# A change to a kernel

A Trainium2 kernel in raw Bass. Each change is traced through the code before it is run; then its result is given, and at the end why.

## The inputs

From the reference program:

~~~python
D_MODEL = 1024
BATCH = 1
SEQ = 1024
DEPTH = 1
CHUNK = 64
Q_BLOCK = 128
MEM_LEN = 256
EPS = 1e-6
MLA_HEADS = 4
MLA_Q_RANK = 256
MLA_KV_RANK = 128
MLA_NOPE = 64
MLA_ROPE = 32
MLA_V = 128
ROPE_THETA = 10000.0
FOX_HEADS = 4
FOX_DIM = 64
CHK_HEADS = 4
CHK_DIM = 64
CHK_LEFT = 8
BAND = (CHK_LEFT + 1) * CHUNK
REL_MAX = 128
REL_SIZE = (CHUNK - 1) + REL_MAX + 1
A_WIDTH = MLA_HEADS * MLA_V
B_WIDTH = FOX_HEADS * FOX_DIM
C_WIDTH = CHK_HEADS * CHK_DIM
MIX_WIDTH = A_WIDTH + B_WIDTH + C_WIDTH
IN_SIZES = (MLA_Q_RANK, MLA_KV_RANK, MLA_ROPE,
            B_WIDTH, B_WIDTH, B_WIDTH, FOX_HEADS,
            C_WIDTH, C_WIDTH, C_WIDTH)
IN_WIDTH = sum(IN_SIZES)
IN_SPLIT_POINTS = tuple(int(v) for v in np.cumsum(IN_SIZES)[:-1])
CROSS_HEADS = 4
CROSS_DIM = 128
CROSS_WIDTH = CROSS_HEADS * CROSS_DIM
FFN_HIDDEN = ((-(-(8 * D_MODEL) // 3) + 255) // 256) * 256
DEPTH_2 = 2
N_A = DEPTH_2 // 2
N_B = DEPTH_2 - N_A
EXPAND = 2
A_WIDTH_2 = EXPAND * D_MODEL
def setup_inputs(seed=0):
    out = dict(first_inputs(seed))
    for name, value in second_inputs(seed + 1).items():
        if name != "x":
            out[name + "_2"] = value
    return out
def setup_inputs(seed=0):
    import zlib
    import numpy as np
    out = dict(_drawn_inputs(seed))
    spreads = {}
    factors = {'norm_cross': 8.0,
     'norm_mem': 8.0,
     'norm_g_2': 4.283,
     'ada_b_2': 3.867,
     'a_scale_2': 3.146,
     'kv_norm_g_2': 8.0,
     'kv_ada_b_2': 8.0,
     'b_sinks_2': 50.548,
     'rel_bias_2': 3.385}
    for name, (base, spread) in spreads.items():
        noise = np.random.default_rng([zlib.crc32(name.encode()), seed]).standard_normal(out[name].shape)
        drawn = base * np.exp(spread * noise) if base else spread * noise
        out[name] = jnp.asarray(drawn.astype(out[name].dtype))
    for name, factor in factors.items():
        out[name] = (out[name] * factor).astype(out[name].dtype)
    return out
~~~

## The kernel

This version passes the check below. Parts that the changes do not touch are left out, as marked.

~~~python
from contextlib import ExitStack
import numpy as np
import concourse.bass as bass
from concourse import mybir
F32 = mybir.dt.float32
F32R = mybir.dt.float32r
BF16 = mybir.dt.bfloat16
ALU = mybir.AluOpType
ACT = mybir.ActivationFunctionType
AX = mybir.AxisListType
P = 128
D = 1024
T = 1024
NK = D // P
HALF = 512
QT = T // P
# ... lines 17 to 21 left out
HD = 64
# ... lines 23 to 29 left out
SWA_HEADS = 16
# ... lines 31 to 59 left out
C_ID, C_ONE, C_CNT, C_EPS = 0, P, 2 * P, 2 * P + 64
# ... lines 61 to 63 left out
def build(nc, dram, out):
    ctx = ExitStack()
    with ctx:
# ... lines 67 to 77 left out
        sink_row = sb("sink_row", [P, SWA_HEADS])
# ... lines 79 to 81 left out
        cact = sb("cact", [P, 8])
# ... lines 83 to 87 left out
        ident, ones = cf[:, C_ID:C_ID + P], cf[:, C_ONE:C_ONE + P]
# ... lines 89 to 98 left out
        h_hi, h_lo = sb("h_hi", [P, NK, T], F32R), sb("h_lo", [P, NK, T], F32R)
        mraw, kv_hi, kv_lo = shared([("mraw", [P, 6, T], F32), ("kv_hi", [P, T], F32R), ("kv_lo", [P, T], F32R)])
        swa_bias, p3, pt3 = shared([("swa_bias", [P, SWA_HEADS, 2 * P], F32), ("p3", [P, 4, 2 * P], F32),
# ... lines 102 to 129 left out
        (swa_q, swa_z, swa_k, swa_v, osb3, gtmp) = shared([
            ("swa_q", [P, NK, T], F32), ("swa_z", [P, NK, T], F32), ("swa_k", [P, 2, T], F32),
# ... lines 132 to 135 left out
        ps = ctx.enter_context(nc.psum_tensor("ps", [P, 8 * HALF], F32))
        def bank(b, n=HALF, at=0):
            return ps[:, b * HALF + at:b * HALF + at + n]
        def pair(p):
            return ps[:, 2 * p * HALF:2 * (p + 1) * HALF]
        chk_vec_d = nc.dram_tensor("chk_vec_d", [HEADS, P, CHK_VEC], F32, kind="Internal").ap()
        swa_vec_d = nc.dram_tensor("swa_vec_d", [SWA_HEADS, P, SWA_VEC], F32, kind="Internal").ap()
# ... lines 143 to 146 left out
        strip_done = [sem(f"strip_done{q}") for q in range(2)]
# ... lines 148 to 174 left out
        kv_k, kv_vt, kv_turned, kv_v, bin_q, bin_z = (sem(n) for n in (
            "kv_k", "kv_vt", "kv_turned", "kv_v", "bin_q", "bin_z"))
# ... lines 177 to 180 left out
        def need(eng, semaphore, value):
            if not isinstance(value, int) or value > 0:
                eng.wait_ge(semaphore, value)
        def strip_split(eng, s, i=0, per=0):
            eng.wait_ge(split_ready[s % 2], s // 2 + 1 + (per // 2) * i)
        def strip_through(eng, s, i=0, per=0):
            eng.wait_ge(strip_done[s % 2], s // 2 + 1 + (per // 2) * i)
# ... lines 188 to 228 left out
        def norm_rstd_ready(eng, n):
            eng.wait_ge(n["sem"]["rstd"], n["done"] + 1)
        def split_plan(order, src, hi, lo, gain, shift=None, norm=None, tmp=None):
            p = dict(order=order, at={k: i for i, k in enumerate(order)}, src=src, hi=hi, lo=lo, gain=gain, shift=shift, norm=norm,
# ... lines 233 to 236 left out
        def split_high(act, p, k):
            i = p["at"][k]
            if p["norm"]:
                act.wait_ge(norm_scaled, p["scaled"] + i + 1)
                src = p["tmp"][:, i % 2, :]
                if p["shift"] is None:
                    ins = act.copy(p["hi"](k), src)
                else:
                    ins = act.activation(p["hi"](k), src, ACT.Identity, bias=p["shift"](k))
            else:
                ins = act.activation(p["hi"](k), p["src"](k), ACT.Copy, scale=p["gain"](k))
# ... lines 248 to 253 left out
        def split_low(dve, p, k):
            i = p["at"][k]
            dve.wait_ge(norm_hi, p["split"] + i + 1)
            hi = rows(p["hi"](k))
            if p["norm"]:
                dve.scalar_tensor_tensor(out=p["lo"](k), in0=p["tmp"][:, i % 2, :], scalar=p["shift"](k), in1=hi,
                                         op0=ALU.add, op1=ALU.subtract).then_inc(norm_lo, 1)
            else:
                dve.scalar_tensor_tensor(out=p["lo"](k), in0=p["src"](k), scalar=p["gain"](k), in1=hi,
# ... lines 263 to 269 left out
        def split_there(eng, p, k=None):
            eng.wait_ge(norm_lo, p["split"] + (len(p["order"]) if k is None else p["at"][k] + 1))
        x_tile = lambda k: xT[:, k, :]
        h_hi_tile, h_lo_tile = (lambda k: h_hi[:, k, :]), (lambda k: h_lo[:, k, :])
        in_order = list(range(NK))
# ... lines 275 to 297 left out
        sp_q = split_plan(in_order, x_tile, h_hi_tile, h_lo_tile, lambda k: gmod[:, 1, k:k + 1],
                          lambda k: adav[:, 24 + k:25 + k], n_kv, tmp5)
        def product(pe, acc, slot, pieces, width=T, before=None, free=None, start=True, stop=True):
            spans = [(a, min(a + HALF, width)) for a in range(0, width, HALF)]
            for j, (w, hi, lo) in enumerate(pieces):
                if before:
                    before(j)
                first, last = start and j == 0, stop and j == len(pieces) - 1
                w_hi, w_lo = split_hi[:, slot, w, :], split_lo[:, slot, w, :]
                for a, b in spans:
                    pe.matmul(acc[:, a:b], w_hi, hi[:, a:b], start=first, stop=False)
                    pe.matmul(acc[:, a:b], w_hi, lo[:, a:b], start=False, stop=False)
                for a, b in spans:
                    mm = pe.matmul(acc[:, a:b], w_lo, hi[:, a:b], start=False, stop=last)
                if free and j < len(pieces) - 1:
                    mm.then_inc(free, 1)
            return mm
        def product_values(pe, accs, slot, kk, hi, lo, first, last):
            w_hi = split_hi[:, slot, 4 * kk:4 * kk + 4, :].rearrange("p a n -> p (a n)")
            w_lo = split_lo[:, slot, 4 * kk:4 * kk + 4, :].rearrange("p a n -> p (a n)")
            for t, acc in enumerate(accs):
                tok = slice(t * P, (t + 1) * P)
                pe.matmul(acc, hi[:, tok], w_hi, start=first, stop=False)
                pe.matmul(acc, hi[:, tok], w_lo, start=False, stop=False)
                mm = pe.matmul(acc, lo[:, tok], w_hi, start=False, stop=last)
            return mm
        def h_pieces(order=range(NK)):
            return [(k, h_hi[:, k, :], h_lo[:, k, :]) for k in order]
        all_h = h_pieces()
        def as_split(pe, p):
            return lambda j: split_there(pe, p, p["order"][j])
        def attention_plan(name, units, per_group, ahead, probs, pt, finish):
# ... lines 330 to 339 left out
            a["slot"], a["before"], ends, at = {}, {}, [], 0
            for u, unit in enumerate(units):
# ... lines 342 to 345 left out
                a["before"][u] = gone[-1] if gone else None
# ... lines 347 to 367 left out
        def batch_copied(eng, a, b):
            kind, n, _ = a["batches"][b]
            if kind == "group":
                eng.wait_ge(a["o_mid"], n)
            else:
                eng.wait_ge(a["copied_" + kind], n)
        def unit_scores(a, u):
            return bank(a["slot"][u], a["units"][u]["n"])
# ... lines 376 to 378 left out
        def attention_pe(pe, a, ready=None):
            units, per = a["units"], a["per"]
            def scores(u):
                unit, old = units[u], a["before"][u]
# ... lines 383 to 386 left out
                elif old is not None:
                    pe.wait_ge(a["max_ready"], old + 1)
                at = unit_scores(a, u)
                for group in unit["scores"]:
                    for j, (q, k, lo, hi) in enumerate(group):
                        mm = pe.matmul(at[:, lo:hi], q, k, start=j == 0, stop=j == len(group) - 1)
                mm.then_inc(a["scored"], 1)
            def turn(u):
                pe.wait_ge(a["exp_done"], u + 1)
                probs = unit_probs(a, u)
                for b, w, b0, nb in a["of_unit"][u]:
                    if b >= 2:
                        batch_copied(pe, a, b - 2)
                    for j in range(nb):
                        mm = pe.transpose(bank(4 + b % 2, P, j * P), probs[:, (b0 + j) * P:(b0 + j + 1) * P], ident)
                    mm.then_inc(a["turned"], 1)
            def weigh(u):
                unit, g = units[u], u // per
                o = bank(6 + g % 2, unit["dv"], (u % per) * unit["dv"])
# ... lines 406 to 414 left out
            def turn_group(g):
# ... lines 416 to 419 left out
                for j in range(4):
                    mm = pe.transpose(bank(4 + b % 2, P, j * P), src[:, j * P:(j + 1) * P], ident)
# ... lines 422 to 431 left out
        def attention_dve(dve, a, link):
            units, per = a["units"], a["per"]
            def maximum(u):
                unit, old = units[u], a["before"][u]
# ... lines 436 to 451 left out
            def copy(u):
                for b, w, b0, nb in a["of_unit"][u]:
                    if a["batches"][b][0] == "dve":
                        dve.wait_ge(a["turned"], w + 1)
                        need(dve, a["weighted"], w - 3)
                        dve.tensor_copy(a["pt"][:, w % 4, 0:nb * P], bank(4 + b % 2, nb * P)).then_inc(a["copied_dve"], 1)
# ... lines 458 to 470 left out
            def normalise(g):
# ... lines 472 to 475 left out
                o = bank(6 + g % 2, per * dv).rearrange("p (h d) -> p h d", d=dv)
# ... lines 477 to 481 left out
            def finish_group(g):
                f = a["finish"]
                src = bank(4 + a["of_group"][g] % 2)
                dve.wait_ge(a["o_turned"], g + 1)
                turned = src.rearrange("p (f q) -> p f q", q=P)
                if f["gate"] is None:
                    dve.wait_ge(a["o_hi"], g + 1)
                    dve.tensor_tensor(f["lo"](g), turned, rows(f["hi"](g)), ALU.subtract).then_inc(a["o_mid"], 1)
                else:
                    need(dve, a["o_lo"], g)
                    dve.tensor_tensor(gtmp[:, :].rearrange("p (f q) -> p f q", q=P), turned, f["gate"](g), ALU.mult)\
                       .then_inc(a["o_mid"], 1)
            def split_gated(g):
                f = a["finish"]
                dve.wait_ge(a["o_hi"], g + 1)
                dve.tensor_tensor(f["lo"](g), gtmp[:, :].rearrange("p (f q) -> p f q", q=P), rows(f["hi"](g)),
                                  ALU.subtract).then_inc(a["o_lo"], 1)
            gated_outputs = a["finish"] and a["finish"]["gate"] is not None
            lag = a["lag"]
            for u in a["steps"]:
# ... lines 502 to 510 left out
                elif 0 <= u < len(units):
# ... lines 512 to 522 left out
        def attention_act(act, a):
            units, per = a["units"], a["per"]
            def exponential(u):
                unit, old = units[u], a["before"][u]
# ... lines 527 to 530 left out
                act.activation(p, unit_scores(a, u) if unit["bias"] is None else p, ACT.Exp,
                               bias=negmax[:, u:u + 1], accum_out=rowsum[:, u:u + 1]).then_inc(a["exp_done"], 1)
            def copy(u):
                for b, w, b0, nb in a["of_unit"][u]:
                    if a["batches"][b][0] == "act":
                        act.wait_ge(a["turned"], w + 1)
                        need(act, a["weighted"], w - 3)
                        act.copy(a["pt"][:, w % 4, 0:nb * P], bank(4 + b % 2, nb * P)).then_inc(a["copied_act"], 1)
            def sink(g):
                u0, u1 = g * per, (g + 1) * per
                act.wait_ge(a["sink_arg"], g + 1)
                act.activation(rowmax[:, u0:u1], rinv[:, u0:u1], ACT.Exp).then_inc(a["sink_exp"], 1)
            def finish_group(g):
                f = a["finish"]
                if f["gate"] is None:
                    act.wait_ge(a["o_turned"], g + 1)
                    src = bank(4 + a["of_group"][g] % 2).rearrange("p (f q) -> p f q", q=P)
# ... lines 548 to 550 left out
                act.copy(f["hi"](g), src).then_inc(a["o_hi"], 1)
# ... lines 552 to 562 left out
        def key_banks(n):
            return [(lo, min(lo + HALF, n)) for lo in range(0, n, HALF)]
# ... lines 565 to 567 left out
        for t in range(QT):
            q_tok = slice(t * P, (t + 1) * P)
            for h in range(HEADS):
                n = (t + 1) * P
                sc = [[(mla_q[0:96, h, q_tok], mla_k[0:96, h, lo:hi], lo, hi)] for lo, hi in key_banks(n)]
                sc[-1].append((ident_bf, chunk_mask, t * P, n))
                mix_units.append(unit(sc, n, [mla_v[:, kb, h * P:(h + 1) * P] for kb in range(t + 1)]))
        for t in range(QT):
            q_tok = slice(t * P, (t + 1) * P)
            for h in range(HEADS):
                n = (t + 1) * P
                r = slice(HD * (h % 2), HD * (h % 2) + HD)
                f = slice(32 * h, 32 * h + 32)
                sc = [[(fox_q[r, h // 2, q_tok], fox_k[r, h // 2, lo:hi], lo, hi),
                       (aug_q[f, q_tok], aug_k[f, lo:hi], lo, hi)] for lo, hi in key_banks(n)]
                sc[-1].append((ident_bf, causal_mask, t * P, n))
                mix_units.append(unit(sc, n, [vbc[:, kb, h * HD:(h + 1) * HD] for kb in range(t + 1)]))
        for t in range(QT):
            q_tok = slice(t * P, (t + 1) * P)
            first = max(0, t - 4)
            for h in range(HEADS):
                r = slice(HD * (h % 2), HD * (h % 2) + HD)
                n = (t + 1 - first) * P
                sc = [[(chk_q[r, h // 2, q_tok], chk_k[r, h // 2, first * P + lo:first * P + hi], lo, hi)]
                      for lo, hi in key_banks(n)]
                mix_units.append(unit(sc, n, [vbc[:, kb, 256 + h * HD:256 + (h + 1) * HD] for kb in range(first, t + 1)],
                                      bias=chk_bias[:, h, CHK_SPAN - n:CHK_SPAN]))
        cross_units = []
        for t in range(QT):
# ... lines 597 to 604 stand in the diff
                r = slice(HD * (h % 2), HD * (h % 2) + HD)
                kv = h // 8
                swa_units.append(unit(
                    [[(swa_q[r, h // 2, t * P:(t + 1) * P], swa_k[r, kv, first * P:(t + 1) * P], 0, n)]], n,
                    [swa_v[:, kb, kv * HD:(kv + 1) * HD] for kb in range(first, t + 1)],
                    bias=swa_bias[:, h, 2 * P - n:2 * P], sink=sinks[:, h:h + 1], sink_index=h // 8 * 8))
        mix_columns = ((0, 512), (512, 768), (768, 1024))
        att_mix = attention_plan("mix", mix_units, HEADS, 2, p1, pt1, None)
        att_mix["dst"] = lambda g: ytok[:, g % QT, mix_columns[g // QT][0]:mix_columns[g // QT][1]]
        def mixed_square(act, g):
            a, b = mix_columns[g // QT]
            act.wait_ge(att_mix["normed"], g + 1)
            need(act, y_sq, g - 1)
            act.activation(sq[:, (g % 2) * HALF:(g % 2) * HALF + b - a], ytok[:, g % QT, a:b], ACT.Square,
                           accum_out=ystat[:, 0, g:g + 1]).then_inc(y_sq, 1)
        def mixed_root(act, p0, p1):
            a, b = mix_columns[p0]
            act.wait_ge(y_sq, QT * p1)
            act.activation(ystat[:, 1, QT * p0:QT * p1], ystat[:, 0, QT * p0:QT * p1], ACT.Sqrt, bias=eps,
                           scale=1.0 / (b - a)).then_inc(y_rms, 1)
        def mixed_inverse(dve, p0, p1):
            dve.wait_ge(y_rms, 2 if p0 else 1)
            dve.reciprocal(ystat[:, 2, QT * p0:QT * p1], ystat[:, 1, QT * p0:QT * p1]).then_inc(y_inv, 1)
            dve.wait_ge(y_inv, 2 if p0 else 1)
        def mixed_scale(dve, part, t):
            a, b = mix_columns[part]
            g = QT * part + t
            dve.tensor_scalar(ytok[:, t, a:b], ytok[:, t, a:b], ystat[:, 2, g:g + 1], None, ALU.mult).then_inc(y_scaled, 1)
        def mixed_act(act, g):
            mixed_square(act, g)
            if g == 2 * QT - 3:
                mixed_root(act, 0, 1)
        def mixed_dve(dve, g):
            if g == 2 * QT - 1:
                mixed_inverse(dve, 0, 1)
            if g >= 2 * QT:
                mixed_scale(dve, 0, g - 2 * QT)
        att_mix["after_act"], att_mix["after_dve"] = mixed_act, mixed_dve
# ... lines 643 to 653 stand in the diff
        swa_one = vflat[0:33, 2 * CHK_VEC:2 * CHK_VEC + SWA_VEC]
        at = 2 * CHK_VEC + SWA_VEC
        chk_vec = vflat[0:HEADS, at:at + CHK_VEC]
        swa_vec = vflat[0:SWA_HEADS, at + CHK_VEC:at + CHK_VEC + SWA_VEC]
        at += CHK_VEC + SWA_VEC
        chk_tab = [vflat[:, at:at + HEADS], vflat[0:REL_SIZE - P, at + HEADS:at + 2 * HEADS]]
        swa_tab = vflat[0:33, at + 2 * HEADS:at + 2 * HEADS + SWA_HEADS]
        assert at + 2 * HEADS + SWA_HEADS <= QT * HALF
        block = ctx.enter_context(nc.Block())
        @block.sync
        def _(sp):
            def load_strip(s, i=0, per=0):
                if not (isinstance(i, int) and s + per * i < 2):
                    strip_split(sp, s - 2, i, per)
                src = dram["strips"][s + per * i] if isinstance(i, int) else \
                    dram["strips"][bass.ds(i * per + s, 1)].rearrange("a p n -> p (a n)")
                sp.dma_start(raw[:, s % 2, :], src).then_inc(raw_loaded[s % 2], 16)
            def load_ada(i, k):
                need(sp, ada_summed, 8 * i + (k - 2 if k >= 3 else (-1, 0, -2)[k]))
                src = dram["ada"][i * 8 + k] if isinstance(i, int) else \
                    dram["ada"][bass.ds(i * 8 + k, 1)].rearrange("a p n -> p (a n)")
                sp.dma_start(ada_raw[:, k % 3, :], src).then_inc(ada_loaded[k % 3], 16)
            sp.dma_start(cols[:, :], dram["cols"]).then_inc(consts_in, 16)
            sp.dma_start(cf[:, :], dram["cf"]).then_inc(consts_in, 16)
            sp.dma_start(mem_raw[:, :, :], dram["memT"]).then_inc(mem_in, 16)
# ... lines 679 to 683 left out
            sp.dma_start(sinks, dram["sinks"].to_broadcast([P, SWA_HEADS])).then_inc(late_in, 16)
# ... lines 685 to 711 left out
        def _(pool):
            def split(r, i=0):
                pool.wait_ge(raw_loaded[r], 16 * i + 16)
                need(pool, strip_done[r], i)
                hi = split_hi[:, r, :, :].rearrange("p a n -> p (a n)")
                lo = split_lo[:, r, :, :].rearrange("p a n -> p (a n)")
                pool.tensor_tensor(hi, raw[:, r, :], ones[:, 0:1].to_broadcast([P, D]), ALU.mult).then_inc(hi_split, 1)
                pool.wait_ge(hi_split, 2 * i + r + 1)
                pool.tensor_tensor(lo, raw[:, r, :], rows(hi), ALU.subtract).then_inc(split_ready[r], 1)
# ... lines 721 to 731 left out
        def _(pe):
            for j in range(4):
                s = S_MEMK + j
                strip_split(pe, s)
                product(pe, bank(j // 2, MEM, (j % 2) * MEM), s % 2,
                        [(k, mem_hi[:, k, :], mem_lo[:, k, :]) for k in range(NK)], MEM,
                        before=as_split(pe, sp_mem) if j == 0 else None).then_inc(strip_done[s % 2], 1)
                if j == 0:
                    pe.wait_ge(consts_in, 16 * 2)
                    pe.wait_ge(mem_sq, 3)
                    for k in range(4):
                        mm = pe.matmul(bank(6, MEM), ones, sq[:, k * MEM:(k + 1) * MEM], start=k == 0, stop=k == 3)
                    mm.then_inc(mem_summed, 1)
            pe.wait_ge(mem_rstd, 2)
            for t in range(2):
                mm = pe.transpose(bank(4, P, t * P), mem_raw[:, 0, t * P:(t + 1) * P], ident)
            mm.then_inc(rstd_turned, 1)
            for j in range(4):
                s = S_MEMV + j
                strip_split(pe, s)
                for kk in range(2):
                    k = 2 * j + kk
                    mm = product_values(pe, [bank(2), bank(3)], s % 2, kk, mem_hi[:, k, :], mem_lo[:, k, :], k == 0, k == NK - 1)
                mm.then_inc(strip_done[s % 2], 1)
# ... lines 756 to 760 left out
            for b, (lo, hi) in ((4, (0, HALF)), (5, (HALF, CHK_VEC))):
                for j in range(2):
                    pe.matmul(bank(b, hi - lo)[0:HEADS, :], chk_tab[j], chk_one[j][:, lo:hi], start=j == 0, stop=j == 1)
            pe.matmul(bank(0, SWA_VEC)[0:SWA_HEADS, :], swa_tab, swa_one, start=True, stop=True).then_inc(vec_summed, 1)
            norm_rstd_ready(pe, n_mix)
            for t in range(QT):
                mm = pe.transpose(bank(6 + t // 4, P, (t % 4) * P), rms[:, t * P:(t + 1) * P], ident)
# ... lines 768 to 771 left out
            for j in range(4):
                s = S_V + j
                strip_split(pe, s)
                for kk in range(2):
                    k = 2 * j + kk
                    mm = product_values(pe, [bank(t) for t in range(QT)], s % 2, kk, h_hi[:, k, :], h_lo[:, k, :],
                                        k == 0, k == NK - 1)
                mm.then_inc(strip_done[s % 2], 1)
            for j in range(12):
# ... lines 781 to 787 left out
                product(pe, pair(j % 2), s % 2, all_h).then_inc(strip_done[s % 2], 1)
# ... lines 789 to 794 left out
            for e in range(2):
                pe.wait_ge(feat_evac, 11 + e)
                product(pe, pair(e), S_UKV % 2, [(e, kv_hi[:, :], kv_lo[:, :])]).then_inc(ukv_k, 1)
            v_hi = split_hi[:, S_UKV % 2, 2:6, :].rearrange("p a n -> p (a n)")
            v_lo = split_lo[:, S_UKV % 2, 2:6, :].rearrange("p a n -> p (a n)")
            for t in range(QT):
                if t >= 4:
                    pe.wait_ge((ukv_act, ukv_dve)[t % 2], (t - 4) // 2 + 2)
                acc, tok = bank(4 + t % 4), slice(t * P, (t + 1) * P)
# ... lines 804 to 806 left out
                mm.then_inc(ukv_tile if t < QT - 1 else strip_done[S_UKV % 2], 1)
            strip_split(pe, S_UQ)
            split_there(pe, sp_cq)
            for h in range(HEADS):
# ... lines 811 to 815 left out
                mm = product(pe, pair(h % 2), S_UQ % 2, [(2 * h + k, q_hi[:, k, :], q_lo[:, k, :]) for k in range(2)])
                mm.then_inc(uq_tile if h < 3 else strip_done[S_UQ % 2], 1)
            def mix_ready(eng, u):
                if u == 0:
                    eng.wait_ge(ukv_act, 5)
                    eng.wait_ge(ukv_dve, 5)
                    eng.wait_ge(kr_copied, 4)
                    eng.wait_ge(uq_act, 4)
                    eng.wait_ge(uq_dve, 4)
                if u == QT * HEADS:
                    eng.wait_ge(aug_done, 16 * 6)
                if u == 2 * QT * HEADS:
                    eng.wait_ge(chk_ready, 2)
            attention_pe(pe, att_mix, mix_ready)
            def turn_mixed(f):
                pe.wait_ge(y_scaled, QT if f < 4 else 2 * QT if f < 6 else 3 * QT)
                for c in range(2):
                    j = 2 * f + c
                    need(pe, y_lo_done, j - 3)
                    for t in range(4):
                        mm = pe.transpose(bank(2 + j % 4, P, t * P), ytok[:, 4 * c + t, f * P:(f + 1) * P], ident)
# ... lines 837 to 842 left out
            for j in range(8):
# ... lines 844 to 846 left out
                product(pe, pair(j % 2), s % 2, all_h, before=mixed_tile if j == 0 else None,
                        free=h_free if j == 7 else None).then_inc(strip_done[s % 2], 1)
            for j in range(4):
# ... lines 850 to 855 left out
                product(pe, pair(j % 2), s % 2, all_h, before=as_split(pe, sp_cross) if j == 0 else None)\
                    .then_inc(strip_done[s % 2], 1)
                if j == 0:
                    norm_sum(pe, n_cross)
            def cross_ready(eng, u):
                if u == 0:
                    eng.wait_ge(cq_evac, 4)
            attention_pe(pe, att_cross, cross_ready)
            pe.wait_ge(att_cross["o_mid"], QT)
            for j in range(4):
                s = S_CO + j
                strip_split(pe, s)
                for e in range(2):
                    need(pe, co_res, 2 * j + e - 1)
                    mm = product(pe, pair(e), s % 2, [(4 * e + k, h_hi[:, k, :], h_lo[:, k, :]) for k in range(4)],
                                 free=h_free if j == 3 and e == 1 else None)
                    mm.then_inc(strip_done[s % 2] if e else co_tile, 1)
            def ffn_group(i, hid, first, ada):
                s0, per = (S_FFN, 0) if first else (S_FFN_FULL, FFN_STRIPS)
                g0, o0 = (0, 0) if first else (FFN_REST + HID * i, 8 + 8 * i)
                for j in range(hid):
# ... lines 877 to 881 left out
                    product(pe, pair(0), 0, h_pieces(cross_order) if first and j == 0 else all_h,
                            before=as_split(pe, sp_ffn) if first and j == 0 else None).then_inc(strip_done[0], 1)
# ... lines 884 to 890 left out
                    product(pe, pair(1), 1, all_h).then_inc(strip_done[1], 1)
                tiles = 8 // hid
                def down(o, ks):
                    if first and o < 2:
                        pe.wait_ge(n_ffn["sem"]["root"], n_ffn["done"] + 1)
                    elif 0 in ks:
                        pe.wait_ge(ffn_res, o0 + o - 1)
                    return product(pe, pair(2 + o % 2), (2 * hid + o // tiles) % 2,
                                   [(hid * (o % tiles) + k, act_hi[:, k, :], act_lo[:, k, :]) for k in ks],
                                   before=(lambda j: pe.wait_ge(ffn_lo, g0 + ks[j] + 1)) if o == 0 else None,
                                   start=ks[0] == 0, stop=ks[-1] == hid - 1)
                every = list(range(hid))
                for o in range(8):
# ... lines 904 to 910 left out
                    elif o == 1:
# ... lines 912 to 914 left out
                    mm.then_inc(strip_done[st % 2] if o % tiles == tiles - 1 else ffn_tile, 1)
                    if ada and o == 6:
                        pe.wait_ge(ada_summed, 8 * i + 8)
                        pe.wait_ge(ffn_gate, g0 + hid)
                        for t in range(16):
                            ins = pe.matmul(bank(0, 1, t), ada_acc[:, t * P:(t + 1) * P], ones[:, 0:1], start=True, stop=True)
# ... lines 921 to 930 left out
            def pool_group(i):
                s0, per = S_POOL, POOL_STRIPS
                for j in range(4):
# ... lines 934 to 938 left out
                    elif j < 2:
# ... lines 940 to 942 left out
                    product(pe, pair(j % 2), j % 2, all_h, before=as_split(pe, sp_pool) if begin else None)\
                        .then_inc(strip_done[j % 2], 1)
                for half in range(2):
                    for e in range(2):
# ... lines 947 to 952 left out
                        product(pe, pair(e), st % 2, all_h).then_inc(strip_done[st % 2], 1)
                    st = 6 + 3 * half
                    strip_split(pe, s0 + st, i, per)
                    for e in range(2):
                        pe.wait_ge(pool_sz, 4 * i + 2 * half + e + 1)
                        if half == 0 and e == 0:
                            pe.wait_ge(pool_plo, 4 * i + 4)
                        mm = product(pe, pair(e), st % 2, [(4 * e + k, p_hi[:, k, :], p_lo[:, k, :]) for k in range(4)])
                        mm.then_inc(strip_done[st % 2] if e else pool_tile, 1)
                for o in range(8):
                    st = 10 + o // 2
                    if o % 2 == 0:
                        strip_split(pe, s0 + st, i, per)
                    if o < 2:
                        pe.wait_ge(pool_g, 4 * i + 3 + o)
                    else:
                        pe.wait_ge(pool_res, 8 * i + o - 1)
                    mm = product(pe, pair(o % 2), st % 2,
                                 [(4 * (o % 2) + k, y_hi[:, k, :], y_lo[:, k, :]) for k in range(4)],
                                 before=(lambda k: pe.wait_ge(pool_ylo, 4 * i + k + 1)) if o == 0 else None)
                    mm.then_inc(strip_done[st % 2] if o % 2 else pool_tile, 1)
            pool_group(0)
            with pe.Fori(1, POOL_GROUPS) as i:
                pool_group(i)
            norm_sum(pe, n_kv)
            pe.wait_ge(pool_res, 8 * POOL_GROUPS)
            for e in range(2):
                strip_split(pe, S_KV + e)
                product(pe, pair(2 + e), (S_KV + e) % 2, all_h, before=None if e else as_split(pe, sp_kv),
                        free=h_free if e else None).then_inc(strip_done[(S_KV + e) % 2], 1)
            for j in range(16):
# ... lines 984 to 1003 stand in the diff
            for j in range(8):
                s = S_BOUT + j
                strip_split(pe, s)
                need(pe, bout_res, j - 1)
                product(pe, pair(j % 2), s % 2, all_h).then_inc(strip_done[s % 2], 1)
            norm_sum(pe, n_fin)
        @block.scalar
        def _(act):
            chain = [0]
            def link(ins):
                chain[0] += 1
                ins.then_inc(act_chain, 1)
                act.wait_ge(act_chain, chain[0])
            act.wait_ge(consts_in, 16 * 2)
            act.wait_ge(mem_in, 16)
            for k in range(NK):
                split_high(act, sp_mem, k)
            for c in range(2):
                act.activation((sq, sq_sum)[c][:, :], mem_raw[:, 4 * c:4 * c + 4, :].rearrange("p k m -> p (k m)"), ACT.Square)\
                   .then_inc(mem_sq, 1)
            act.wait_ge(mem_summed, 1)
            split_there(act, sp_mem)
            act.activation(mem_raw[:, 0, :], bank(6, MEM), ACT.Sqrt, bias=eps, scale=1.0 / D).then_inc(mem_rstd, 1)
            for k in range(NK):
# ... lines 1028 to 1031 left out
            act.copy(tok_rstd[:, 0:2], bank(4, 2 * P).rearrange("p (t c) -> p t c", c=P)[:, :, 0]).then_inc(rstd_cols, 1)
# ... lines 1033 to 1035 left out
            for m in range(2):
                act.activation(mem_v[:, m, :], bank(2 + m), ACT.Copy, scale=tok_rstd[:, m:m + 1]).then_inc(memv_evac, 1)
            act.wait_ge(vec_summed, 1)
            act.copy(chk_vec[:, 0:HALF], bank(4)[0:HEADS, :]).then_inc(vec_copied, 1)
            act.copy(chk_vec[:, HALF:CHK_VEC], bank(5, CHK_VEC - HALF)[0:HEADS, :]).then_inc(vec_copied, 1)
            act.copy(swa_vec, bank(0, SWA_VEC)[0:SWA_HEADS, :]).then_inc(vec_copied, 1)
# ... lines 1042 to 1045 left out
            act.dma_start(swa_vec_d, swa_vec.unsqueeze(1).to_broadcast([SWA_HEADS, P, SWA_VEC])).then_inc(vec_out, 16)
# ... lines 1047 to 1054 left out
            for t in range(0, QT, 2):
                act.activation(vbc[:, t, :], bank(t), ACT.Copy, scale=tok_rstd[:, 2 + t:3 + t]).then_inc(v_evac[0], 1)
# ... lines 1057 to 1065 left out
            link(act.activation(mraw[0:HEADS, 5, :], mraw[0:HEADS, 4, :], ACT.Exp))
# ... lines 1067 to 1086 left out
            for t in range(0, QT, 2):
                act.wait_ge(ukv_tile, t + 1)
                act.copy(mla_v[:, t, :], bank(4 + t % 4)).then_inc(ukv_act, 1)
            for h in range(HEADS):
# ... lines 1091 to 1094 left out
                act.mul(mla_q[0:NOPE, h, :], pair(h % 2)[0:NOPE, :], (NOPE + ROPE) ** -0.5).then_inc(uq_act, 1)
            attention_act(act, att_mix)
            for f in range(NK):
                if f == 2:
                    mixed_root(act, 1, 3)
                for c in range(2):
                    j = 2 * f + c
                    act.wait_ge(y_turned, j + 1)
                    act.activation(h_hi[:, f, c * HALF:(c + 1) * HALF], bank(2 + j % 4), ACT.Copy, scale=col("outn", f)).then_inc(y_hi_done, 1)
# ... lines 1104 to 1119 left out
            act.activation(cact[:, :], col("c", 0, 8), ACT.Silu).then_inc(cact_ready, 1)
# ... lines 1121 to 1135 left out
            def ffn_group(i, hid, first):
                g0 = 0 if first else FFN_REST + HID * i
                for j in range(hid):
                    act.wait_ge(ffn_gate, g0 + j + 1)
                    act.activation(gated[:, j % 2, :], gated[:, j % 2, :], ACT.Silu).then_inc(ffn_silu, 1)
# ... lines 1141 to 1159 left out
            for g in range(POOL_GROUPS):
# ... lines 1161 to 1166 left out
                for half in range(2):
                    for e in range(2):
# ... lines 1169 to 1171 left out
                        act.activation(sz[:, e, :], pair(e), ACT.Silu).then_inc(pool_sz, 1)
                    for e in range(2):
                        t = 2 * half + e
                        act.wait_ge(pool_g, 4 * g + t + 1)
                        act.copy(y_hi[:, t, :], (pool_a, pool_b)[e][:, 16:]).then_inc(pool_yhi, 1)
            for k in range(NK):
                act.wait_ge(pool_res, 8 * (POOL_GROUPS - 1) + k + 1)
                norm_square(act, n_kv, k)
            norm_root(act, n_kv)
            for k in range(NK):
                split_high(act, sp_kv, k)
            for k in range(NK):
                if k < NK - 1:
                    act.wait_ge(h_free, NK - 1 + 3 + k + 1)
                else:
                    strip_through(act, S_KV + 1)
                split_high(act, sp_q, k)
            split_there(act, sp_q)
            act.dma_start(x_spill_d, xT[:, :, :].rearrange("p k t -> p (k t)")).then_inc(x_spilled, 16)
            strip_through(act, S_KV)
            for kv in range(2):
                for e in range(2):
                    act.copy(swa_k[HD * e:HD * e + HD, kv, :], pair(2)[HD * kv:HD * kv + HD, :]).then_inc(kv_k, 1)
            act.wait_ge(x_spilled, 16)
            act.dma_start(swa_bias[:, :, :], bass.AP(swa_vec_d.tensor, P - 1, [[SWA_VEC - 1, P], [P * SWA_VEC, SWA_HEADS], [1, 2 * P]]))\
# ... lines 1197 to 1206 stand in the diff
            for k in range(NK):
                act.wait_ge(bout_res, k + 1)
                norm_square(act, n_fin, k)
                act.activation(out_sb[:, k, :], xT[:, k, :], ACT.Copy, scale=col("final2", k)).then_inc(out_scaled, 1)
            norm_root(act, n_fin)
            for i in range(NK - len(POOL_OUT)):
                act.wait_ge(out_dve, i + 1)
                act.dma_start(out[:, i, :], out_sb[:, i, :]).then_inc(out_done, 16)
            for i, k in enumerate(POOL_OUT):
                act.wait_ge(out_pool, i + 1)
                act.dma_start(out[:, k, :], out_sb[:, k, :]).then_inc(out_done, 16)
            act.wait_ge(out_done, 16 * NK)
        @block.vector
        def _(dve):
            chain = [0]
            def link(ins):
                chain[0] += 1
                ins.then_inc(dve_chain, 1)
                dve.wait_ge(dve_chain, chain[0])
            dve.wait_ge(consts_in, 16 * 2)
            dve.wait_ge(mem_in, 16)
            for k in range(NK):
                split_low(dve, sp_mem, k)
            dve.wait_ge(mem_sq, 2)
            dve.tensor_tensor(sq[:, :], sq[:, :], sq_sum[:, :], ALU.add).then_inc(mem_sq, 1)
# ... lines 1232 to 1238 left out
            for j in range(2):
                strip_through(dve, S_MEMK + 2 * j + 1)
                dve.tensor_tensor(mem_k[:, 2 * j:2 * j + 2, :], bank(j).rearrange("p (h m) -> p h m", m=MEM),
# ... lines 1242 to 1246 left out
            for t in range(1, QT, 2):
                dve.tensor_scalar(vbc[:, t, :], bank(t), tok_rstd[:, 2 + t:3 + t], None, ALU.mult).then_inc(v_evac[1], 1)
# ... lines 1249 to 1282 left out
            for j in range(8):
                dstf, factor = ((fox_q, HD ** -0.5), (fox_k, 1.0), (chk_q, HD ** -0.5), (chk_k, 1.0))[j // 2]
# ... lines 1285 to 1300 left out
            for t in range(1, QT, 2):
# ... lines 1302 to 1305 left out
                dve.tensor_copy(mla_v[:, t, :], bank(4 + t % 4)).then_inc(ukv_dve, 1)
# ... lines 1307 to 1318 left out
            for f in range(NK):
# ... lines 1320 to 1324 left out
                for c in range(2):
                    j = 2 * f + c
                    dve.wait_ge(y_hi_done, j + 1)
                    dve.scalar_tensor_tensor(out=h_lo[:, f, c * HALF:(c + 1) * HALF], in0=bank(2 + j % 4), scalar=col("outn", f),
                                             in1=rows(h_hi[:, f, c * HALF:(c + 1) * HALF]), op0=ALU.mult, op1=ALU.subtract)\
# ... lines 1330 to 1368 left out
            def ada_add(i, k):
                r = k % 3
                dve.wait_ge(ada_loaded[r], 16 * ((3, 3, 2)[r] * i + k // 3 + 1))
                if k == 0:
                    dve.tensor_scalar(ada_acc[:, :], ada_raw[:, r, :], cact[:, 0:1], None, ALU.mult).then_inc(ada_summed, 1)
                else:
                    dve.wait_ge(ada_summed, 8 * i + k)
                    dve.scalar_tensor_tensor(out=ada_acc[:, :], in0=ada_raw[:, r, :], scalar=cact[:, k:k + 1],
                                             in1=ada_acc[:, :], op0=ALU.mult, op1=ALU.add).then_inc(ada_summed, 1)
            def ffn_group(i, hid, first, ada, end=False):
# ... lines 1379 to 1395 left out
                for o in range(8):
# ... lines 1397 to 1405 left out
                    if ada and o == 6:
                        dve.wait_ge(ada_cols, i + 1)
                        dve.tensor_tensor(adav[:, bass.ds(i * 16, 16)], bank(0, 16), cols[:, bass.ds(i * 16 + COLS["adab"], 16)], ALU.add)\
# ... lines 1409 to 1457 left out
                        else:
                            strip_through(dve, s0 + 6 + 3 * half)
                        dve.wait_ge(pool_sz, 4 * g + t + 1)
                        if e == 0:
                            dve.wait_ge(pool_ylo if half else pool_plo, 4 * g + (2 if half else 4))
                        dve.scalar_tensor_tensor(out=(pool_a, pool_b)[e][:, 16:], in0=pair(e), scalar=col("ascale", 4 * g + t),
                                                 in1=sz[:, e, :], op0=ALU.mult, op1=ALU.mult).then_inc(pool_g, 1)
                    for e in range(2):
                        t = 2 * half + e
                        dve.wait_ge(pool_yhi, 4 * g + t + 1)
                        dve.tensor_tensor(y_lo[:, t, :], (pool_a, pool_b)[e][:, 16:], rows(y_hi[:, t, :]), ALU.subtract)\
                           .then_inc(pool_ylo, 1)
                for o in range(8):
                    if o % 2 == 0:
                        dve.wait_ge(pool_tile, 6 * g + 2 + o // 2 + 1)
                    else:
                        strip_through(dve, s0 + 10 + o // 2)
                    need(dve, pool_res, 8 * g + o - 7)
                    dve.scalar_tensor_tensor(out=xT[:, o, :], in0=pair(o % 2), scalar=adav[:, 16 + o:17 + o],
                                             in1=xT[:, o, :], op0=ALU.mult, op1=ALU.add).then_inc(pool_res, 1)
                    for k in late_tiles(o) if g == POOL_GROUPS - 1 else ():
                        norm_add(dve, n_kv, k)
            norm_add(dve, n_kv, NK - 1)
            norm_inverse(dve, n_kv)
            norm_rstd_ready(dve, n_kv)
# ... lines 1483 to 1489 stand in the diff
            dve.wait_ge(late_in, 16 * 2)
            attention_dve(dve, att_swa, link)
            for j in range(8):
                strip_through(dve, S_BOUT + j)
                if j == 0:
                    dve.wait_ge(x_again, 16)
                dve.scalar_tensor_tensor(out=xT[:, j, :], in0=pair(j % 2), scalar=adav[:, 40 + j:41 + j],
                                         in1=xT[:, j, :], op0=ALU.mult, op1=ALU.add).then_inc(bout_res, 1)
                for k in late_tiles(j):
                    norm_add(dve, n_fin, k)
            norm_add(dve, n_fin, NK - 1)
            norm_inverse(dve, n_fin)
            norm_rstd_ready(dve, n_fin)
            dve.wait_ge(out_scaled, NK)
            for k in range(NK - len(POOL_OUT)):
                dve.tensor_tensor(out_sb[:, k, :], out_sb[:, k, :], rms5[:, :], ALU.mult).then_inc(out_dve, 1)
def _strip_tiles(w, tiles, k0, nk):
    parts = [w[(k0 + k) * P:(k0 + k + 1) * P, t * P:(t + 1) * P] for t in tiles for k in range(nk)]
    parts += [np.zeros((P, P), w.dtype)] * (8 - len(parts))
    return np.stack(parts, 1).reshape(P, 8 * P)
def _strip_rows(w, k0):
    return np.concatenate([w[k0 * P:(k0 + 1) * P], w[(k0 + 1) * P:(k0 + 2) * P]], 1)
def _strips(v):
    out = []
    w_ckv = v["w_ckv"][0]
    out += [_strip_tiles(w_ckv, [t], 0, 8) for t in range(4)]
# ... lines 1516 to 1522 left out
    out += [_strip_rows(np.concatenate([fv, cv], 1), 2 * j) for j in range(4)]
    feats = np.concatenate([c_q, c_kv, misc, fq, fk, cq, ck], 1)
    out += [_strip_tiles(feats, [t], 0, 8) for t in range(12)]
    uq = v["w_uq"][0].reshape(256, HEADS, 96)
    uq = np.concatenate([uq, uq[:, :, 80:96], uq[:, :, 64:80]], 2).reshape(256, HEADS * P)
    ukv = v["w_ukv"][0].reshape(P, HEADS, NOPE + MLA_DV)
    ukv = np.concatenate([ukv[:, :, :NOPE].reshape(P, 256), ukv[:, :, NOPE:].reshape(P, 512)], 1)
    out += [_strip_tiles(ukv, range(6), 0, 1)]
    out += [_strip_tiles(uq, range(4), 0, 2)]
    out += [_strip_tiles(v["w_o"][0], [t], 0, 8) for t in range(8)]
    out += [_strip_tiles(v["w_cq"][0], [t], 0, 8) for t in range(4)]
    out += [_strip_tiles(v["w_co"][0], [2 * t, 2 * t + 1], 0, 4) for t in range(4)]
    gu, down = v["w_gu"][0], v["w_down"][0]
    for k0 in [0] + list(range(FFN_REST, FFN_TILES, HID)):
        hid = HID if k0 else FFN_REST
        for t in range(k0, k0 + hid):
            out += [_strip_tiles(gu, [t], 0, 8), _strip_tiles(gu, [FFN_TILES + t], 0, 8)]
        n = 8 // hid
        out += [_strip_tiles(down, range(n * o, n * o + n), k0, hid) for o in range(hid)]
    a_in, a_out = v["a_w_in_2"][0], v["a_w_out_2"][0]
    for g in range(POOL_GROUPS):
        wg = v["a_w_group_2"][0, g]
        u = [_strip_tiles(a_in, [4 * g + j], 0, 8) for j in range(4)]
        z = [_strip_tiles(a_in, [16 + 4 * g + j], 0, 8) for j in range(4)]
        gg = [_strip_tiles(wg, [2 * j, 2 * j + 1], 0, 4) for j in range(2)]
# ... lines 1548 to 1554 stand in the diff
def _columns(a):
    return np.asarray(a).reshape(-1, P).T
def _constants():
    cf = np.zeros((P, N_CF), np.float32)
    cf[:, C_ID:C_ID + P] = np.eye(P)
    cf[:, C_ONE:C_ONE + P] = 1.0
    t = np.arange(16)
    for g, w in enumerate(POOL_WINDOWS):
        cf[:, C_CNT + 16 * g:C_CNT + 16 * g + 16] = w / np.minimum(t + 1, w)
    cf[:, C_EPS] = EPS
    cf[:, C_EPS + 1] = EPS * EPS
    q, k = np.arange(P)[:, None], np.arange(P)[None, :]
    masks = [np.eye(P), np.where(k // CHUNK <= q // CHUNK, 0.0, NEG), np.where(k <= q, 0.0, NEG)]
    cb = np.concatenate(masks, 1).astype(mybir.dt.np(BF16))
    pos = np.arange(T, dtype=np.float32)
    inv = np.float32(10000.0) ** (-np.arange(0, ROPE, 2, dtype=np.float32) / np.float32(ROPE))
    ang = pos[None, :] * inv[:, None]
    cos, sin = np.cos(ang), np.sin(ang)
    table = np.concatenate([cos, cos, -sin, sin], 0).astype(np.float32)
    rope = np.stack([table * np.float32((NOPE + ROPE) ** -0.5), table], 1)
    t = np.arange(CHK_VEC)
    rel = np.clip(CHK_SPAN - 1 - t, -(CHUNK - 1), P) + CHUNK - 1
    chk_one = (np.arange(REL_SIZE)[:, None] == rel[None, :]).astype(np.float32)
    dist = 2 * P - 1 - np.arange(SWA_VEC)
    n = np.maximum(dist, 0)
# ... lines 1580 to 1590 left out
def kernel(**inputs):
# ... lines 1592 to 1607 left out
    arrays["swa_tab"] = np.concatenate([v["rel_bias_2"], np.ones((1, SWA_HEADS), np.float32)], 0)
# ... lines 1609 to 1618 left out
~~~

## The check

Each version is built for the chip and then run in the instruction-level simulator with its race detector on. The run must end, and the outputs must be finite and agree with the reference within bounds. A version can fail by a data race, a semaphore race, a deadlock, NaN or inf, wrong values, a read of memory that it has not written, or a refusal by the build. The simulator fills memory that was never written with NaN and refuses most reads of bytes that still belong to an earlier tile.

## Change 1, to the kernel above

~~~diff
--- before.py
+++ after.py
@@ -597,8 +597,8 @@
             for h in range(HEADS):
                 cross_units.append(unit([[(cross_q[:, h, t * P:(t + 1) * P], mem_k[:, h, :], 0, MEM)]], MEM,
                                         [mem_v[:, kb, h * P:(h + 1) * P] for kb in range(2)]))
-        swa_units = []
-        for t in range(QT):
+        swa_units, swa_order = [], list(range(1, QT)) + [0]
+        for t in swa_order:
             first = max(0, t - 1)
             n = (t + 1 - first) * P
             for h in range(SWA_HEADS):
@@ -643,11 +643,12 @@
         att_cross = attention_plan("cross", cross_units, HEADS, 3, p2, pt2, dict(
             osb=lambda g: osb2[:, g % 2, :], depth=2, gate=None,
             hi=lambda g: h_hi[:, 0:4, g * P:(g + 1) * P], lo=lambda g: h_lo[:, 0:4, g * P:(g + 1) * P]))
+        def swa_place(tensor, g):
+            t = swa_order[g // 2]
+            return tensor[:, 4 * (g % 2):4 * (g % 2) + 4, t * P:(t + 1) * P]
         att_swa = attention_plan("swa", swa_units, 8, 3, p3, pt3, dict(
             osb=lambda g: osb3[:, :], depth=1,
-            gate=lambda g: swa_z[:, 4 * (g % 2):4 * (g % 2) + 4, (g // 2) * P:(g // 2 + 1) * P],
-            hi=lambda g: h_hi[:, 4 * (g % 2):4 * (g % 2) + 4, (g // 2) * P:(g // 2 + 1) * P],
-            lo=lambda g: h_lo[:, 4 * (g % 2):4 * (g % 2) + 4, (g // 2) * P:(g // 2 + 1) * P]))
+            gate=lambda g: swa_place(swa_z, g), hi=lambda g: swa_place(h_hi, g), lo=lambda g: swa_place(h_lo, g)))
         att_swa["sink_arg"], att_swa["sink_exp"] = sem("swa_sink_arg"), sem("swa_sink_exp")
         vflat = vbc[:, :, :].rearrange("p t n -> p (t n)")
         chk_one = [vflat[:, 0:CHK_VEC], vflat[0:REL_SIZE - P, CHK_VEC:2 * CHK_VEC]]
@@ -984,20 +985,20 @@
                 s = S_BIN + j
                 strip_split(pe, s)
                 if 2 <= j < 10:
-                    pe.wait_ge(bin_q, j - 1)
+                    pe.wait_ge(bin_z, j - 1)
                 elif j >= 10:
-                    pe.wait_ge(bin_z, j - 9)
+                    pe.wait_ge(bin_q, j - 9)
                 product(pe, pair(j % 2), s % 2, all_h, before=None if j else as_split(pe, sp_q)).then_inc(strip_done[s % 2], 1)
                 if j == 0:
                     pe.wait_ge(kv_vt, 1)
                     for t in range(QT):
-                        mm = pe.transpose(bank(6 + t // 4, P, (t % 4) * P), swa_z[:, 0, t * P:(t + 1) * P], ident)
+                        mm = pe.transpose(bank(6 + t // 4, P, (t % 4) * P), swa_q[:, NK - 1, t * P:(t + 1) * P], ident)
                     mm.then_inc(kv_turned, 1)
             def swa_ready(eng, u):
+                if u < SWA_HEADS and u % 2 == 0:
+                    eng.wait_ge(bin_q, u // 2 + 1)
                 if u == 0:
-                    eng.wait_ge(bin_q, 8)
                     eng.wait_ge(kv_k, 4)
-                    eng.wait_ge(bin_z, 8)
                     eng.wait_ge(kv_v, 1)
             attention_pe(pe, att_swa, swa_ready)
             pe.wait_ge(att_swa["o_lo"], 2 * QT)
@@ -1197,10 +1198,12 @@
                .then_inc(swa_in, 16)
             for j in range(8):
                 strip_through(act, S_BIN + j)
-                act.mul(swa_q[:, j, :], pair(j % 2), HD ** -0.5).then_inc(bin_q, 1)
+                act.activation(swa_z[:, j, :], pair(j % 2), ACT.Silu).then_inc(bin_z, 1)
             for j in range(8):
                 strip_through(act, S_BIN + 8 + j)
-                act.activation(swa_z[:, j, :], pair(j % 2), ACT.Silu).then_inc(bin_z, 1)
+                act.mul(swa_q[:, j, :], pair(j % 2), HD ** -0.5).then_inc(bin_q, 1)
+                if j == 0:
+                    act.activation(cact[:, :], cact[:, :], ACT.Exp)
             attention_act(act, att_swa)
             act.wait_ge(att_swa["o_lo"], 2 * QT)
             act.dma_start(xT[:, :, :].rearrange("p k t -> p (k t)"), x_spill_d).then_inc(x_again, 16)
@@ -1483,7 +1486,7 @@
             split_scaled(dve, sp_kv)
             split_scaled(dve, sp_q)
             strip_through(dve, S_KV + 1)
-            dve.tensor_copy(swa_z[:, 0, :], pair(3)).then_inc(kv_vt, 1)
+            dve.tensor_copy(swa_q[:, NK - 1, :], pair(3)).then_inc(kv_vt, 1)
             dve.wait_ge(kv_turned, 1)
             dve.tensor_copy(swa_v[:, :, :].rearrange("p t n -> p (t n)"), pair(3)).then_inc(kv_v, 1)
             dve.wait_ge(swa_in, 16)
@@ -1548,7 +1551,7 @@
         out += u + z[0:2] + gg[0:1] + z[2:4] + gg[1:2]
         out += [_strip_tiles(a_out, [2 * o, 2 * o + 1], 4 * g, 4) for o in range(4)]
     out += [_strip_tiles(v["w_kv_2"], [t], 0, 8) for t in range(2)]
-    out += [_strip_tiles(v["b_w_in_2"][0], [t], 0, 8) for t in range(16)]
+    out += [_strip_tiles(v["b_w_in_2"][0], [t], 0, 8) for t in list(range(8, 16)) + list(range(8))]
     out += [_strip_tiles(v["b_w_out_2"][0], [t], 0, 8) for t in range(8)]
     assert len(out) == N_STRIPS
     return np.stack(out)
~~~

### Trace

1. The diff, hunk by hunk.
 - Units: `swa_order` becomes 1..7, 0; 128 SWA units are built in that order, 16 heads per token tile.
 - `swa_place` maps group g to token tile `swa_order[g // 2]` for gate, hi and lo (`swa_z`, `h_hi`, `h_lo`).
 - PE loop over 16 `S_BIN` strips: waits for j 2..9 now on `bin_z`, for j 10..15 on `bin_q`; the KV transpose source is `swa_q[:, NK - 1, ...]` into banks 6 and 7.
 - `swa_ready`: the waits `bin_q, 8` and `bin_z, 8` at u 0 are removed; a wait `bin_q, u // 2 + 1` is put at even u below 16.
 - ACT: Silu strips first (`swa_z`, `bin_z`), scaled q strips second (`swa_q`, `bin_q`), plus an in-place Exp on `cact`.
 - DVE: the V tile is staged in `swa_q[:, 7, :]`, not `swa_z[:, 0, :]`.
 - Host: `b_w_in_2` tiles 8..15 come before 0..7.

2. Does the host order match the device order? Strip j 0..7 now carries tiles 8..15, which were the second eight and went to `swa_z`; ACT sends j 0..7 to `swa_z` and j 8..15 to `swa_q`. The list has 16 entries, so the `N_STRIPS` assertion is unaffected. Consistent.

3. Does the unit order match the output order? Unit u has t = `swa_order[u // 16]`; groups hold 8 units, so g // 2 is the same index. g 0 gives t 1, heads 0..7, `swa_z[:, 0:4, 128:256]`. A middle group, g 7, gives index 3, t 4, heads 8..15, slice 4:8. g 15 gives index 7, t 0, 0:128. Each unit computes its own `first` and n (256, or 128 for t 0), and its keys and bias travel with it. `sink_index=h // 8 * 8` depends on the head only. Every token column is written once per half.

4. Are the PSUM waits in the strip loop right? Strip j uses pair j % 2, so it must follow the evacuation of strip j-2. j 2 waits `bin_z` 1, which is strip 0; j 9 waits `bin_z` 8, strip 7; j 10 waits `bin_q` 1, strip 8; j 15 waits `bin_q` 6, strip 13. Each count is exact, and each semaphore is incremented by ACT alone. The loop itself is safe. On leaving it, PE has learnt of `bin_z` 8 and `bin_q` 6. It has not learnt that strip 14 (pair 0, banks 0 and 1) or strip 15 (pair 1, banks 2 and 3) was read out.

5. Is the staging buffer safe? DVE writes `swa_q[:, 7, :]` then increments `kv_vt`; PE waits `kv_vt` 1 at j 0 and transposes. ACT overwrites `swa_q[:, 7, :]` after `strip_through(act, S_BIN + 15)`, whose increment sits on a later PE matmul; TensorE completes matmuls in program order. The in-loop order closes it. Whether another tensor of the shared region underlies that tile is decided in omitted lines.

6. Is the added Exp legal and harmless? `cact` is [P, 8] F32 in SBUF, written by ACT's Silu. Its printed readers are the DVE `ada_add` calls; PE waits for `ada_summed` in the FFN, and everything leading to `S_BIN` comes after those groups. ACT gets there through `strip_through`, so the readers are finished. No later printed line reads it. Exp of modest Silu values is finite. Closed by that wait chain.

7. Are the q operands ready for the first scores? u 0..15 have h = u and read `swa_q[r, h // 2, ...]`. u 0 needs tile 0, `bin_q` 1; u 14 needs tile 7, `bin_q` 8; odd u shares the tile of u-1. As input readiness this is exact. For `swa_z`, PE met `bin_z` 8 at j 9, and the DVE gate multiply follows PE through `o_turned`. Both operand questions close.

8. The removed `bin_q, 8` had a second duty: it also said that pairs 0 and 1 had been evacuated. What now protects those banks? `attention_pe` writes scores with `start=j == 0` into `bank(a["slot"][u], n)`. Turned probabilities use `bank(4 + b % 2, ...)` and outputs `bank(6 + g % 2, ...)`, so scores have banks 0..3 left to them. The slot formula is mostly omitted, but it begins with `at` 0, and any of these four banks belongs to the still-unread strip 14 or 15.

9. Run by hand. PE issues the strip 14 product into banks 0 and 1, then, knowing only `bin_q` 6, the strip 15 product into banks 2 and 3. Then u 0: `bin_q` 1 is already met, `kv_k` 4 and `kv_v` 1 were reached around strip 0. `a["before"][0]` has no earlier occupant, so no `max_ready` wait. The matmul for u 0 is issued. u 1 has no ready wait; u 2 asks `bin_q` 2, also met. The plan runs 3 ahead, so these scores come before the first `turn`, whose `exp_done` wait would put PE behind ACT.

10. Meanwhile ACT runs `strip_through(act, S_BIN + 14)`, `act.mul(swa_q[:, 6, :], pair(0), ...)`, then the same for strip 15 and `pair(1)`. These raise `bin_q` to 7 and 8. The first PE wait asking for 7 is at u 12 and for 8 at u 14, far behind the first scores. So ACT's reads of pairs 0 and 1 and PE's score writes into those banks have no ordering edge.

11. Could something else order them? `strip_split(pe, S_BIN + 15)` concerns a weight slot freed by PE's own `strip_done`, not by ACT. `kv_v` comes from DVE before the q strips. DVE's `max_ready` and ACT's `exp_done` come only after a score exists. The lines between `def scores` and the `elif` are omitted; what is printed there guards against an earlier score unit, and u 0 has none.

12. Is it more than formal? Strip 14's read probably finishes during the long strip 15 product. Strip 15's read begins exactly as PE goes on to the scores. The Trainium skill's PSUM page says that TensorE writing and ScalarE reading one bank and quadrant together is not arbitrated, raises `PSUM_COLLISION` and corrupts the read. A score landing in banks 2 or 3, or in bank 0 under a late ACT, overwrites unread q values.

13. Weighing: operand order, host strips, staging tile and Exp all hold on the printed lines. The replacement of one whole wait by staggered waits covers the reads of `swa_q` but drops the release of banks 0..3. Every schedule lacks the edge, so a race detector should meet it at the first score units, before any value check. A data race on PSUM between ACT's last q evacuations and PE's first SWA scores is the forecast.

Verdict before the run: it fails with a data race (chance of passing: 8 in 100).

### Result

The version failed with a data race.

~~~text
PsumBankConflict: PSUM bank conflict (core 0): PE WRITE(ps) and the earlier Activation READ(ps) both use PSUM bank 0, partitions 0-31, and nothing orders them: the earlier instruction is Activation instruction #560 and engine PE is only synchronized with Activation instructions through #559.
Prior Instruction I-11268 : ACT Activation wait:S[strip_done0]>=91 out=[dt.float32@swa_q_set+6144:[[8192, 128], [1, 1024]]] in=[dt.float32@ps_set:[[4096, 128], [1, 1024]], 0, 0.125, 0] func=ActivationFunctionType.Identity  update:S[bin_q]++1
Current Instruction I-8335 :  PE Matmult wait:S[kv_v]>=1 out=[dt.float32@ps_set:[[4096, 128], [1, 256]]] in=[dt.float32@swa_k_set:[[2048, 64], [1, 256]], dt.float32@swa_q_set+128:[[8192, 64], [1, 128]]] start_tensor_calc=True stop_tensor_calc=True tile_size=(64, 128) tile_position=(0, 0)  update:S[swa_scored]++1
~~~

## Trying a fix

Steps 8 to 10 found it: Activation instruction #560 is strip 14's `act.mul` from `pair(0)`, while PE knows Activation only through #559, `bin_q` 6. Scores in banks 0 and 1 need `bin_q` 7; those in banks 2 and 3 need 8.

~~~diff
--- before.py
+++ after.py
@@ -996,6 +996,6 @@
                     mm.then_inc(kv_turned, 1)
             def swa_ready(eng, u):
-                if u < SWA_HEADS and u % 2 == 0:
-                    eng.wait_ge(bin_q, u // 2 + 1)
+                if u < SWA_HEADS:
+                    eng.wait_ge(bin_q, max(u // 2 + 1, 7 if att_swa["slot"][u] < 2 else 8))
                 if u == 0:
                     eng.wait_ge(kv_k, 4)
~~~

Each of the first 16 units now waits for the evacuation of the pair that holds its score bank, and still for its q tile. ACT reaches `bin_q` 8 after strips 14 and 15 alone, so no cycle arises. Scores may still start while strip 15 is being read. The remaining risk is a fault that the early stop hid, in the reordered groups or the moved staging tile; the trace of both makes that small. Chance of passing: 88 in 100.

The patched version passed the check.

The pass bears out the cause: with PE held for the read of the pair under each score bank, nothing else fails in the simulator; the patched version was not run on a chip. The patch cures the fault with only the order the banks need. It gives up most of the stagger: unit 0, whose score is in bank 0, already waits for seven of the eight q tiles, and from the first unit in bank 2 or 3 on, all eight are waited for. The reordered groups and the staging tile passed only together.

## Why change 1 failed

Before the change strips 14 and 15 were z strips, so `bin_z, 8` at u 0 released their pairs to the scores; `bin_q, 8` was already met in the strip loop. The rule is the skill page's: TensorE writing and ScalarE reading one bank and quadrant together is not arbitrated and mostly gives the read wrong data. A chip is exposed; how often the two overlap is not run.

The trace in hindsight. Step 8 decided it by seeing that a removed wait had also released pairs 0 and 1; step 9 ran it to the failing matmul. Step 8 is false in the wait it names: in the kernel before the change `bin_q, 8` covered only strips 0 to 7, and the wait that released strips 14 and 15 was `bin_z, 8`. Only in the new strip order does `bin_q, 8` have that duty, so the forecast stands.

The failing run settles the slot doubt of step 8 for u 0: its score is in bank 0. The strip 15 collision in steps 10 and 12 is not named by the message, and slots of later units rest on left-out lines; the patched version reads them from `att_swa["slot"][u]` and so needs no guess. The 3-ahead order in step 9 also rests on left-out lines, and the timing guess in step 12 is not tested; the finding needs neither. The trace named no second fault, and the patched version showed none.

To carry over. When a full wait on evacuations is removed, or replaced by staggered waits for the evacuated data, check whether it also released the PSUM banks that were read, and compare the last evacuations still unconfirmed with the next writer's banks.
